# A change to a kernel

A Trainium2 kernel in raw Bass. Each change is traced through the code before it is run; then its result is given, and at the end why.

## The inputs

From the reference program:

~~~python
D_MODEL = 1024
BATCH = 1
SEQ = 512
DEPTH = 1
DEC_BATCH = 8
DEC_SEQ = 4
PAST_LEN = 4096
PAGE_SIZE = 128
N_BRANCH = 4
BRANCH_W = D_MODEL // N_BRANCH
GDN_H = 4
GDN_DK = 64
GDN_DV = BRANCH_W // GDN_H
HG_H = 4
HG_DK = 64
HG_DV = BRANCH_W // HG_H
SSD_H = 8
SSD_P = BRANCH_W // SSD_H
SSD_N = 64
SSD_G = 2
ML_H = 4
ML_DK = 64
ML_DV = BRANCH_W // ML_H
CONV_K = 4
CHUNK = 64
D_FF = -(-8 * D_MODEL // (3 * 256)) * 256
EPS = 1e-6
NEG = -1e30
GDN_CONV_W = 2 * GDN_H * GDN_DK + GDN_H * GDN_DV
SSD_CONV_W = SSD_H * SSD_P + 2 * SSD_G * SSD_N
IN_SPLITS = (GDN_CONV_W, GDN_H * GDN_DV, GDN_H, GDN_H,
             HG_H * HG_DK, HG_H * HG_DK, HG_H * HG_DV, HG_H * HG_DV,
             SSD_H * SSD_P, SSD_CONV_W, SSD_H,
             ML_H * ML_DK, ML_H * ML_DK, ML_H * ML_DV, ML_H * ML_DV, ML_H, ML_H,
             N_BRANCH * D_MODEL)
kernel_name = 'hybrid_gdn_hgrn2_ssd_mlstm_step'
~~~

The reference program's inputs, by name, type and shape:

~~~text
x_prompt: float32 [1, 512, 1024]
x_sample: float32 [8, 4, 1024]
c_prompt: float32 [1, 1024]
c_sample: float32 [8, 1024]
state_gdn: float32 [1, 8, 4, 64, 64]
state_gdn_conv: float32 [1, 8, 3, 768]
state_hgrn: float32 [1, 8, 4, 64, 64]
state_ssd: float32 [1, 8, 8, 64, 32]
state_ssd_conv: float32 [1, 8, 3, 512]
state_mlstm_c: float32 [1, 8, 4, 64, 64]
state_mlstm_n: float32 [1, 8, 4, 64]
state_mlstm_m: float32 [1, 8, 4]
ada_w: float32 [1, 1024, 6144]
ada_b: float32 [1, 6144]
norm1_w: float32 [1, 1024]
norm2_w: float32 [1, 1024]
w_in: float32 [1, 1024, 7960]
gdn_conv_w: float32 [1, 4, 768]
gdn_conv_b: float32 [1, 768]
gdn_a_log: float32 [1, 4]
gdn_dt_bias: float32 [1, 4]
gdn_norm_w: float32 [1, 64]
hg_lb_logits: float32 [1, 256]
hg_norm_w: float32 [1, 64]
ssd_conv_w: float32 [1, 4, 512]
ssd_conv_b: float32 [1, 512]
ssd_a_log: float32 [1, 8]
ssd_dt_bias: float32 [1, 8]
ssd_d: float32 [1, 8]
ssd_norm_w: float32 [1, 256]
ml_b_i: float32 [1, 4]
ml_b_f: float32 [1, 4]
ml_norm_w: float32 [1, 64]
w_branch: float32 [1, 4, 256, 1024]
w_out: float32 [1, 1024, 1024]
ffn_w_in: float32 [1, 1024, 5632]
ffn_w_out: float32 [1, 2816, 1024]
final_norm_w: float32 [1024]
~~~

## The kernel

This version passes the check below. Parts that the changes do not touch are left out, as marked.

~~~python
from contextlib import ExitStack
import numpy as np
import concourse.bass as bass
from concourse import mybir
F32 = mybir.dt.float32
F32R = mybir.dt.float32r
U32 = mybir.dt.uint32
ALU = mybir.AluOpType
ACT = mybir.ActivationFunctionType
AX = mybir.AxisListType
P = 128
D = 1024
KD = D // P
T = 512
B0, C0, SCR = 5120, 8704, 11264
NB, ND = 8, 4
NS = NB * ND
TA = T + NS
HN = TA // 2
NT = T // P
FF = 2816
KF = FF // P
DK = 64
EPS = 1e-6
BIG = 1e30
R = 4
# ... lines 27 to 34 stand in the diff
BR = [GV, GV + 1, HI, HI + 1, SX, SX + 1, MV, MV + 1]
CONV_G, CONV_S = [0, 1, 2, 3, 4, 5], [18, 19, 20, 21]
R_G, R_S, R_M, NR, R_I, R_B = 4, 32, 64, 96, 96, 100
T_G, T_S, T_M, NCOL = 0, 4, 12, 16
LEVELS = [1, 2, 4, 8, 16, 32]
Y_BANK = [6, 0, 2, 6, 0]
MERGED, MERGED_HI = [0, 1, 2, 3, 6, 7, 8, 9], [14, 15, 16, 17, 28, 29, 4, 5]
GBUF = [10, 11, 24, 25, 20, 21]
Z_TILES = [2 * g + c for g in Z_ORDER for c in range(2)]
LAG = 8
PIECE = KF // 2 * P
M_GATE = len(Z_TILES)
M_WOUT = M_GATE + 4 * KD
M_FFA = M_WOUT + KD
M_FFB = M_FFA + 2 * KF
K_ID, K_B64, K_ONE, K_NEGS, K_RST, K_OWN, K_SGN, K_SUM = 0, 128, 256, 384, 416, 960, 968, 969
K_M64, K_NEG64, K_ID64, K_N = 978, 1362, 1426, 1490
V_ADAB, V_N1, V_N2, V_NF, V_GCW, V_GCB, V_SCW, V_SCB, V_1 = 0, 48, 56, 64, 72, 96, 102, 118, 122
V_SN, V_GN, V_HN, V_MN, V_2 = 122, 124, 125, 126, 127
def host_constants():
    c = np.zeros((P, K_N), np.float32)
    i = np.arange(P)
    c[:, K_ID:K_ID + P] = np.eye(P)
    c[:, K_B64:K_B64 + P] = i[:, None] // DK == i[None] // DK
    c[:, K_ONE:K_ONE + P] = 1
    m, l = i[:, None], i[None]
    for n, s in enumerate(LEVELS):
        c[:, K_M64 + n * DK:K_M64 + (n + 1) * DK] = ((m % DK // (2 * s) == l // (2 * s)) & (m % (2 * s) < s) & (l % (2 * s) >= s))[:, :DK]
    c[:, K_NEG64:K_NEG64 + DK] = np.where(m % DK <= l[:, :DK], 0, -BIG)
    c[:, K_ID64:K_ID64 + DK] = m % DK == l[:, :DK]
    m, l = m[:NS], l[:, :NS]
    c[:NS, K_NEGS:K_NEGS + NS] = np.where((m <= l) & (m // ND == l // ND), 0, -BIG)
    reset = np.ones(TA)
    reset[0:T:DK] = 0
    reset[T::ND] = 0
    c[:, K_RST:K_RST + TA] = reset
    c[:NS, K_OWN:K_OWN + NB] = i[:NS, None] // ND == np.arange(NB)
# ... lines 72 to 152 left out
SEQUENCE += [("mix", _n) for _n in range(EARLY)]
for _n in range(8):
    SEQUENCE += [("ada", _n), ("turn", _n)]
SEQUENCE += [("mix", _n) for _n in range(EARLY, 2 * len(MIX_ORDER))]
# ... lines 157 to 169 left out
def units_through(f):
    return TILE_DONE[2 * MIX_ORDER.index(f // 2) + f % 2]
NEEDS = {
# ... lines 173 to 192 left out
SAMPLE_COSTS = {"g_tokens": 0.9, "g_scale": 1.3, "g_bcast": 0.4, "g_diff": 0.7, "g_decay": 0.34, "g_kk": 0.5, "g_lower": 1.0,
                "g_first": 0.4, "g_t1": 0.3, "g_x": 0.5, "g_xc": 0.3, "g_y": 0.5, "g_upd": 0.8, "g_qk": 0.5, "g_aq": 0.3,
                "g_sk": 0.5, "g_skc": 0.25, "g_u": 2.2, "g_uc": 0.5, "g_ut": 0.4, "g_utc": 3.3, "g_out": 2.2, "g_outc": 0.6,
                "g_state": 2.0, "g_statec": 3.4, "h_qk": 0.4, "h_diag": 0.6, "h_dec": 0.5, "h_sc": 0.42, "h_add": 1.0,
                "h_kd": 0.6, "h_tok": 0.5, "h_tokc": 0.6, "h_out": 2.2, "h_outc": 3.2, "h_state": 2.0, "h_statec": 3.4,
# ... lines 198 to 208 left out
def shared_order(chains):
# ... lines 210 to 215 left out
    split, stage_ = 1, 0
    for e in range(2):
        when[("lo", 0, e)] = 0.0
    left = {c: sum(cost(name, eng, t) + 0.1 for t, name, eng in stages) for c, stages in chains.items()}
    while unit < UNITS or any(at[c] < len(chains[c]) for c in chains):
        best = None
        for c in chains:
            if at[c] >= len(chains[c]):
                continue
            t, name, eng = chains[c][at[c]]
            needs = [when.get(("x", n[1]) if n[0] == "x" else n) for n in NEEDS.get((c, t, name), [])]
            if None in needs:
                continue
            start = max([free[eng], ready[c]] + needs)
            rank = start - WEIGHT * left[c]
            if best is None or rank < best_rank - 1e-9:
                best, best_rank = (start, c, t, name, eng), rank
        if evac:
            start = max(free["act"], evac[0][0])
            if best is None or start <= best[0]:
                best = (start, "x", evac[0][1], "read", "act")
        late, freed = when.get(("s", NT, "s_statec")), when.get(("x", ADA_READ[6]))
        late = max(late, freed + LOADED) if late is not None and freed is not None else None
        if split < (EARLY if late is None else len(mix_tiles)):
            e, side = stage_ // 2, stage_ % 2
            need = ("hi", split, e) if side else ("half", split - 1, e)
            if need in when:
                eng = "dve" if side else "act"
                start = max(free[eng], when[need], late if split >= EARLY else 0.0)
                if best is None or start <= best[0]:
                    best = (start, "x", split, ("lo" if side else "hi") + str(e), eng)
        if unit < UNITS:
            kind, v = SEQUENCE[unit]
            bank = part_ % 2 if kind == "mix" else 0 if kind == "ada" else 1
            needs = [("x", BANK_FREE[(unit, bank)])] if BANK_FREE[(unit, bank)] else []
            if kind == "turn":
# ... lines 252 to 257 stand in the diff
            start = max([free["pe"]] + [when.get(n, 0.0) for n in needs] + ([late + 4.0] if behind and late else []))
            if filler and known:
                for c in chains:
                    if at[c] < len(chains[c]):
                        t, name, eng = chains[c][at[c]]
                        begin = max(free[eng], ready[c]) + (0.0 if eng == "pe" else cost(name, eng, t) + 0.1)
                        if begin < start + FILL:
                            known = False
            if known and (best is None or start < best[0]):
                best = (start, "x", unit, f"part{part_}", "pe")
        start, c, t, name, eng = best
        if c == "x" and name == "read":
            free[eng] = start + 0.5
            when[("x", t + 1)] = free[eng]
            evac.pop(0)
        elif c == "x" and eng != "pe":
            free[eng] = start + 0.7
            when[(name[:2], split, stage_ // 2)] = free[eng] + 0.1
            stage_ += 1
            if stage_ == 4:
                split, stage_ = split + 1, 0
        elif c == "x":
            kind, v = SEQUENCE[t]
            free[eng] = start + {"mix": 1.55, "ada": 0.9, "turn": 0.9}[kind]
            if kind == "mix" and part_ % 2:
                when[("half", v, part_ // 2)] = free[eng] + 0.1
            if (unit, part_) in RESULT:
                evac.append((free[eng] + 0.1, RESULT[(unit, part_)]))
            part_ += 1
            if part_ == PARTS[kind]:
                unit, part_ = unit + 1, 0
        else:
            free[eng] = start + cost(name, eng, t)
            ready[c] = free[eng] + 0.1
            when[(c, t, name)] = ready[c]
            at[c] += 1
            left[c] -= cost(name, eng, t) + 0.1
        out.append((c, t, name, eng))
    while evac:
        out.append(("x", evac.pop(0)[1], "read", "act"))
    return out
def trunk(nc, A, O):
    ctx = ExitStack()
    with ctx:
# ... lines 302 to 306 left out
        ps = ctx.enter_context(nc.psum_tensor("ps", [P, 8, 512], F32))
# ... lines 308 to 332 left out
        twice = [("ring", [P, R, SLOT]),
# ... lines 334 to 336 left out
                 ("high", [P, KD, TA])]
        guards = [nc.sbuf_tensor(name, shape, F32) for name, shape in twice]
        ring, hT, pj, scr, _ = (g.__enter__() for g in guards)
# ... lines 340 to 349 left out
        Q_s, Q_g, Q_h, Q_c = (pj[:, f:f + 2, :].rearrange("k a n -> k (a n)")[:, 0:1024].rearrange("k (p b v) -> k p b v", p=2, b=NB)
                              for f in (SZ, GZ, HG, SB))
# ... lines 352 to 387 left out
        gates = [pj[:, f, :] for f in GBUF] + [Er[:, :], Vr[:, :]]
        def piece(m):
            if m < M_GATE:
                n, e = first["z"] + m // 2, m % 2
                return n, ring[:, n % R, :].rearrange("p (k c) -> p k c", k=KD)[:, :, e * P:(e + 1) * P]
            if m < M_WOUT:
                n, e = first["gate"] + (m - M_GATE) // 2, m % 2
# ... lines 395 to 416 left out
        d_q = {n: sem(f"d_q_{n}") for n in ("gdn", "hgrn", "ssd", "mlstm")}
# ... lines 418 to 420 left out
        w_split_hi, w_split = sem("w_split_hi"), sem("w_split")
        w_done = sem("w_done")
        gate_read = sem("gate_read")
# ... lines 424 to 426 left out
        z_ready = sem("z_ready")
        q_out = {n: sem(f"q_out_{n}") for n in ("ssd", "gdn", "hgrn", "mlstm")}
# ... lines 429 to 448 left out
        gdn = Chain(gdn_s, [s for t in (PRE, *PAIRS) for s in gdn_stages(t)])
        hgrn = Chain(hgrn_s, [s for t in (PRE, *PAIRS) for s in hgrn_stages(t)])
# ... lines 451 to 458 left out
        phases = [("ada1", 8), ("window", len(MIX_ORDER) + 16), ("z", len(Z_ORDER)), ("gate", 16), ("wout", 4), ("ffa", 22), ("ffb", 16)]
# ... lines 460 to 463 left out
        counts = dict(phases)
        window, last_unit, load_of = [("ada1", n) for n in range(8)], {}, {}
        for u, (kind, v) in enumerate(SEQUENCE):
            if kind == "mix" and v % 2 == 0:
                load_of[("mixer", v // 2)] = len(window)
                window.append(("mixer", v // 2))
            if kind == "mix":
                last_unit[("mixer", v // 2)] = RESULT[(u, 3)]
            if kind == "ada":
                for e in range(2):
                    load_of[("ada2", 2 * v + e)] = len(window)
                    window.append(("ada2", 2 * v + e))
# ... lines 476 to 484 left out
        def _(sp):
# ... lines 486 to 492 left out
            def load(kind, slot, idx):
                full = ring[:, slot, :]
                if kind in ("ada1", "ada2", "mixer", "z", "wout"):
                    src = kp({"ada1": "ada_w", "ada2": "ada_w", "mixer": "w_in", "z": "w_in", "wout": "w_out"}[kind])
                    if kind in ("mixer", "z"):
                        c0 = GROUP_COLS[(MIX_ORDER if kind == "mixer" else Z_ORDER)[idx]]
# ... lines 499 to 508 left out
                elif kind == "ffa":
                    dst = full.rearrange("p (k e c) -> p k e c", k=KD, e=2)
                    for e in range(2):
                        sp.dma_start(dst[:, :, e, :], kp("ffn_w_in")[:, :, bass.ds(idx * P + e * FF, P)]).then_inc(w_in_slot[slot], 16)
                else:
                    dst = full[:, 0:11 * P].rearrange("p (k c) -> p k c", c=P)
                    e, d = idx
                    for k0, k1 in ((0, 6), (6, 11)):
                        sp.dma_start(dst[:, k0:k1, :], kp("ffn_w_out")[:, 11 * e + k0:11 * e + k1, bass.ds(d * P, P)]).then_inc(w_in_slot[slot], 16)
            def vectors():
                rows = lambda a, n: A[a].rearrange("o (r c) -> (o r) c", c=P)
                for name, at, n in (("ada_b", V_ADAB, 48), ("norm1_w", V_N1, 8), ("norm2_w", V_N2, 8),
                                    ("gdn_conv_b", V_GCB, 6), ("ssd_conv_b", V_SCB, 4)):
                    sp.dma_start(vrow[at:at + n, 0, :], rows(name, n)).then_inc(d_vec, 16)
                sp.dma_start(vrow[V_NF:V_NF + 8, 0, :], A["final_norm_w"].rearrange("(r c) -> r c", c=P)).then_inc(d_vec, 16)
                sp.dma_start(vrow[V_GCW:V_GCW + 24, 0, :], A["gdn_conv_w"].rearrange("o k (r c) -> (o k r) c", c=P)).then_inc(d_vec, 16)
                sp.dma_start(vrow[V_SCW:V_SCW + 16, 0, :], A["ssd_conv_w"].rearrange("o k (r c) -> (o k r) c", c=P)).then_inc(d_vec, 16)
                sp.dma_start(vrow[0:2, 1, :], rows("ssd_norm_w", 2)).then_inc(d_vec, 16)
                for n, name in enumerate(("gdn_norm_w", "hg_norm_w", "ml_norm_w")):
                    for h in range(2):
                        sp.dma_start(vrow[2 + n:3 + n, 1, h * DK:(h + 1) * DK], A[name]).then_inc(d_vec, 16)
                sp.dma_start(hrow[0:1, 256:264], A["ssd_d"]).then_inc(d_vec, 16)
                sp.dma_start(hrow[0:1, 0:256], A["hg_lb_logits"]).then_inc(d_vec, 16)
            def slot_of(kind, idx):
                return (first[kind] + idx) % R
            for idx in range(counts["ada1"]):
                if idx == R:
                    vectors()
                if idx >= R:
                    sp.wait_ge(w_used, idx - R + 1)
                load("ada1", slot_of("ada1", idx), idx)
            sp.wait_ge(zeroed, 1)
            for at, c0, w in ((R_G, C_GA, 4), (R_S, C_DT, 8), (R_M, C_MF, 4), (R_B, C_GB, 4), (R_I, C_MI, 4)):
                sp.dma_start(wsm[:, :, at:at + w], kp("w_in")[:, :, c0:c0 + w]).then_inc(d_wsm, 16)
            for at, name, c in ((R_G, "gdn_dt_bias", 0), (R_S, "ssd_dt_bias", 0), (R_M, "ml_b_f", 0),
                                (R_G, "gdn_a_log", 1), (R_S, "ssd_a_log", 1), (R_M, "ml_b_i", 2)):
# ... lines 545 to 551 stand in the diff
                if held == "ada1":
                    sp.wait_ge(w_used, hidx + 1)
                else:
                    sp.wait_ge(x_done, last_unit[(held, hidx)] + 1)
                load(kind, n % R, idx)
                if n == 11:
                    pre.after(sp, 0, "xc7")
                    sp.dma_start(x_out, part(0, KD * TA)).then_inc(d_xout, 16)
                    sp.dma_start(s_hist[0:3 * NB, :], A["state_ssd_conv"][0].rearrange("b k c -> (b k) c")).then_inc(d_hist, 16)
                    pre.after(sp, 0, "norm1")
                    sp.wait_ge(d_xout, 16)
                    sp.dma_start(g_hist[0:3 * NB, :], A["state_gdn_conv"][0].rearrange("b k c -> (b k) c")).then_inc(d_hist, 16)
                if n == 14:
                    for p in range(2):
                        for q in range(2):
                            at, h = slice(q * DK, (q + 1) * DK), 2 * p + q
                            for Qx, name, d in ((Q_g, "state_gdn", "gdn"), (Q_h, "state_hgrn", "hgrn")):
                                sp.dma_start(Qx[at, p], A[name][0, :, h].rearrange("b k v -> k b v")).then_inc(d_q[d], 16)
                            sp.dma_start(Q_n[at, p, :], A["state_mlstm_n"][0, :, h].rearrange("b k -> k b")).then_inc(d_q["mlstm"], 16)
                    for g in range(2):
                        for j in range(4):
                            sp.dma_start(Qs(Q_s)[g * DK:(g + 1) * DK, j], A["state_ssd"][0, :, 4 * g + j].rearrange("b n v -> n b v")).then_inc(d_q["ssd"], 16)
            rest.after(sp, NT, "s_statec")
            for p in range(2):
                for q in range(2):
                    sp.dma_start(Q_c[q * DK:(q + 1) * DK, p], A["state_mlstm_c"][0, :, 2 * p + q].rearrange("b k v -> k b v")).then_inc(d_q["mlstm"], 16)
            stored_at = [0]
            def store(dst, src):
                sp.dma_start(dst, src).then_inc(stored, 16)
                stored_at[0] += 16
            def heads(dst, S):
                for p in range(2):
                    for q in range(2):
                        store(dst[2 * p + q], S[q * DK:(q + 1) * DK, p])
            def qheads(dst, S, name):
                for p in range(2):
                    for q in range(2):
                        sp.dma_start(dst[:, 2 * p + q].rearrange("b k v -> k b v"), S[q * DK:(q + 1) * DK, p]).then_inc(q_out[name], 16)
            def lift_weights(d):
                if d >= 2:
                    sp.wait_ge(lin_done, 4 * (d - 1))
                sp.dma_start(wb_slot[d % 2], A["w_branch"][0].rearrange("n (k p) c -> p (n k) c", p=P)[:, :, d * P:(d + 1) * P]).then_inc(d_wb[d % 2], 16)
            for g in range(2):
                for j in range(4):
                    sp.dma_start(O[13][0, :, 4 * g + j].rearrange("b n v -> n b v"), Qs(Q_s)[g * DK:(g + 1) * DK, j]).then_inc(q_out["ssd"], 16)
                    store(O[5][0, 0, 4 * g + j], S_s[g * DK:(g + 1) * DK, j])
            gdn.after(sp, NT, "g_statec")
            qheads(O[10][0], Q_g, "gdn")
# ... lines 600 to 606 stand in the diff
                load("gate", slot_of("gate", idx), idx)
                if idx == 1:
                    hgrn.after(sp, PAIRS[-1], "h_outc1")
                    lift_weights(0)
                    rest.after(sp, NT, "m_normc")
                    lift_weights(1)
                    qheads(O[15][0], Q_c, "mlstm")
                if idx in (2, 3, 4):
                    out, S = ((4, S_h), (2, S_g), (7, S_c))[idx - 2]
                    if idx == 3:
                        gdn.after(sp, PAIRS[-1], "g_outc11")
                    heads(O[out][0, 0], S)
                if idx in (5, 6):
                    p = idx - 5
                    for q in range(2):
                        store(O[16][0, :, 2 * p + q].rearrange("b k -> k b"), Q_n[q * DK:(q + 1) * DK, p, :])
                        store(O[8][0, 0, 2 * p + q].unsqueeze(1), S_n[q * DK:(q + 1) * DK, p, 0:1])
                if idx == 7:
                    store(O[9][0].rearrange("o h -> h o"), MTr[R_M:R_M + 4, T - 1:T])
                    store(O[17][0].rearrange("b h -> h b"), MTr[R_M:R_M + 4, T + ND - 1:TA:ND])
                    sp.dma_start(part(0, KD * TA), x_out).then_inc(d_xin, 16)
                if idx >= 8 and idx % 2 == 0:
                    lift_weights(idx // 2 - 2)
            for idx in range(R):
                sp.wait_ge(w_split, M_GATE + 2 * (counts["gate"] - R + idx) + 2)
                load("wout", slot_of("wout", idx), idx)
                if idx % 2 == 0:
                    lift_weights(6 + idx // 2)
            for idx in range(R):
                sp.wait_ge(w_split, M_WOUT + 2 * idx + 2)
                load("ffa", slot_of("ffa", idx), idx)
            with sp.Fori(0, 4) as i:
                for r in range(R):
                    sp.wait_ge(w_split, i * (2 * R) + (M_FFA + 2 * r + 2))
                    load("ffa", slot_of("ffa", r), i * R + (R + r))
            for idx in range(5 * R, counts["ffa"]):
                sp.wait_ge(w_split, M_FFA + 2 * (idx - R) + 2)
                load("ffa", slot_of("ffa", idx), idx)
            for idx in range(R):
                sp.wait_ge(w_split, M_FFB - 2 * (R - idx) + 2)
                load("ffb", slot_of("ffb", idx), (idx % 2, idx // 2))
            with sp.Fori(0, 3) as i:
                for r in range(R):
                    sp.wait_ge(w_split, i * R + (M_FFB + r + 1))
# ... lines 651 to 657 left out
            for name, n in (("ssd", 8), ("gdn", 4), ("hgrn", 4), ("mlstm", 4)):
                sp.wait_ge(q_out[name], 16 * n)
# ... lines 660 to 679 left out
        def _(pe):
# ... lines 681 to 697 left out
            for d in range(KD):
# ... lines 699 to 705 left out
                for h in range(2):
                    last = mm(ps[:, 4 + h, 0:HN], ones, hT[:, d, h * HN:(h + 1) * HN], d == 0, d == KD - 1)
# ... lines 708 to 715 left out
            def sum_squares(d, n):
                pe.wait_ge(squared, n + d + 1)
                for h in range(2):
                    last = mm(ps[:, 4 + h, 0:HN], ones, pair_buf[d % 2][:, h * HN:(h + 1) * HN], d == 0, d == KD - 1)
# ... lines 720 to 724 left out
            def unit_part(u, part_):
# ... lines 726 to 729 left out
                if kind == "mix":
# ... lines 731 to 734 left out
                    for k in range(4 * e, 4 * e + 4):
                        if v == 0 and h == 0:
                            pe.wait_ge(h_split, k + 2)
                        c = slice(h * HN, (h + 1) * HN)
                        last = three(ps[:, bank, 0:HN], wh[:, k % 4, :], wl[:, k % 4, :], h_hi[:, k, c], h_lo[:, k, c], k == 0, k == KD - 1)
# ... lines 740 to 858 left out
            def gdn_pe():
# ... lines 860 to 864 left out
                for n in range(4):
                    gdn.begin(pe, PRE, f"g_l2_{n}")
                    for h in range(2):
                        last = mm(ps[:, 4 + h, 0:HN], b64, part(544 * n, TA)[:, h * HN:(h + 1) * HN])
# ... lines 869 to 1126 left out
            def rest_pe():
                rest.begin(pe, PRE, "s_w")
                pe.wait_ge(h_split, KD + 1)
                for h in range(2):
                    c = slice(h * HN, (h + 1) * HN)
                    for k in range(KD):
                        last = three(ps[:, 2 + h, 0:HN], wsm_hi[:, k, :], wsm_lo[:, k, :], h_hi[:, k, c], h_lo[:, k, c], k == 0, k == KD - 1)
# ... lines 1134 to 1148 left out
                for t in range(NT + 1):
# ... lines 1150 to 1161 left out
                    for r in blocks_of(t):
                        for g in range(2):
                            mm(ps[r, 2 + g, 0:l], pj[half(g), SB, tok(r)], pj[half(g), SC, tok(r)])
                    tr(ps[0:w, 2, 128:256], pj[:, SB, c])
# ... lines 1166 to 1202 left out
                    pe.wait_ge(d_q["ssd"], 128)
# ... lines 1204 to 1222 left out
                for t in range(NT + 1):
# ... lines 1224 to 1257 left out
                    else:
                        rest.begin(pe, t, "m_out")
                        pe.wait_ge(d_q["mlstm"], 128)
# ... lines 1261 to 1286 left out
            def product(m, bank, hi, lo, start=True, stop=True, at=None, tiles_split=None, tiles=act_split):
                pe.wait_ge(w_split, (m if at is None else at) + 1)
                wh, wl = parts(m)
                n = len(hi)
                for k in range(n):
                    if tiles_split is not None:
                        pe.wait_ge(tiles, tiles_split + k + 1)
                    for h in range(2):
                        c = slice(h * HN, (h + 1) * HN)
                        o = ps[:, bank + h, 0:HN]
# ... lines 1297 to 1299 left out
                last.then_inc(w_done, 1)
            h_parts = [h_hi[:, k, :] for k in range(KD)], [h_lo[:, k, :] for k in range(KD)]
            for k in range(M_WOUT + LAG):
                if k < M_WOUT:
                    if k >= 2:
                        pe.wait_ge(gate_read, k - 1)
                    product(k, 2 * (k % 2), *h_parts)
                if 2 <= k < 6:
                    n = k - 2
                    mid.begin(pe, 0, f"o_ss{n}")
                    for f in range(2):
                        for h in range(2):
                            last = mm(ps[:, 4 + 2 * f + h, 0:HN], ones if n == 2 else b64, rms[n][f][:, h * HN:(h + 1) * HN])
                    last.then_inc(mid_s, 1)
                if k >= M_GATE + LAG:
                    j = k - M_GATE - LAG
# ... lines 1316 to 1322 left out
                    for h in range(2):
                        for kk in range(2):
                            last = mm(ps[:, 4 + 2 * (j % 2) + h, 0:HN], wb_slot[d % 2][:, 2 * n + kk, :],
                                      pj[:, BR[2 * n + kk], h * HN:(h + 1) * HN], kk == 0, kk == 1)
# ... lines 1327 to 1347 left out
            pe.wait_ge(w_split, M_FFA + 2)
            for k in range(KD):
                pe.wait_ge(act_split, KD + 2 + k)
                for e in range(2):
                    wh, wl = parts(M_FFA + e)
                    for h in range(2):
                        c = slice(h * HN, (h + 1) * HN)
                        last = three(ps[:, 4 * e + h, 0:HN], wh[:, k, :], wl[:, k, :], h_hi[:, k, c], h_lo[:, k, c], k == 0, k == KD - 1)
                    if k == KD - 1:
                        last.then_inc(w_done, 1)
# ... lines 1358 to 1400 left out
        def _(act):
            pre.begin(act, 0, "silc")
            act.wait_ge(d_c, 32)
            act.activation(ctok(pj)[0:NB + 1, :], ctok(pj)[0:NB + 1, :], ACT.Silu).then_inc(pre_s, 1)
            def ada_out(b):
                act.activation(ada_rows[:, b * 512:(b + 1) * 512], ps[:, (2, 3, 6, 7)[b], :], ACT.Copy)
            for d in range(KD):
# ... lines 1408 to 1410 left out
                pre.begin(act, 0, f"xc{d}")
                act.activation(xT0[:, d, 0:T], ps[:, 0, :], ACT.Copy)
                act.activation(xT0[:, d, T:TA], ps[:, 1, 0:NS], ACT.Copy)
                act.drain().then_inc(pre_s, 1)
            act.wait_ge(w_used, KD)
            ada_out(3)
            def rsqrt(chain, name, dst, src, scale):
                chain.begin(act, 0, name)
                act.wait_ge(zeroed, 2)
                act.activation(dst, src, ACT.Ln, scale=scale, bias=colp[:, 3:4])
                act.drain()
                act.activation(dst, dst, ACT.Exp, scale=-0.5)
                act.drain().then_inc(chain.sem, 1)
            two = lambda b: b.rearrange("p (h n) -> p h n", h=2)
            rsqrt(pre, "rs1", two(rstd[:, :]), ps[:, 4:6, 0:HN], 1.0 / D)
            def weights_high(i, e):
                raw, _ = mix_weights(i, e)
                n = load_of[("mixer", i // 2)]
                landed(act, n % R, n)
                if i and e == 0:
                    act.wait_ge(x_half, i)
                elif i:
                    act.wait_ge(x_done, TILE_DONE[i - 1])
                act.activation(mix_hi(e), raw, ACT.Copy).then_inc(x_split_hi, 1)
            for e in range(2):
                weights_high(0, e)
            pre.begin(act, 0, "norm1")
            act.wait_ge(normed, 1)
            act.activation(h_hi[:, :, T:TA], hT[:, :, T:TA], ACT.Copy).then_inc(h_split_hi, 1)
            for k in range(KD):
                act.wait_ge(normed, k + 2)
                act.activation(h_hi[:, k, 0:T], hT[:, k, 0:T], ACT.Identity, bias=mod[:, k, 0:1]).then_inc(h_split_hi, 1)
            act.drain().then_inc(pre_s, 1)
            def read_group(g):
                act.wait_ge(x_done, g + 1)
                u, part_ = READ_OF[g]
# ... lines 1447 to 1454 stand in the diff
                else:
                    c0 = 16 + 4 * v
                    act.activation(mod[:, c0:c0 + 4, :].rearrange("p c b -> p (c b)"), ps[:, 1, 0:36], ACT.Copy).then_inc(x_read, 1)
            def gdn_act():
                for n, f in enumerate(CONV_G):
                    gdn.begin(act, PRE, f"g_silu{n}")
                    act.activation(pj[:, f, :], g_acc[:, 544 * (n % 2):544 * (n % 2 + 1)], ACT.Silu).then_inc(gdn_s, 1)
                    yield
                for n in range(4):
                    gdn.begin(act, PRE, f"g_l2r{n}")
                    x = part(2176 + 544 * n, TA)
                    act.activation(two(x), ps[:, 4:6, 0:HN], ACT.Ln, bias=colp[:, 3:4])
                    act.drain()
                    act.activation(x, x, ACT.Exp, scale=-0.5).then_inc(gdn_s, 1)
                    yield
                for t in PAIRS:
                    w, n4 = (P, 512) if t < NT else (NS, 4 * NS)
                    gdn.begin(act, t, "g_decay")
                    act.activation(gD[0:w, 0:n4], gD[0:w, 0:n4], ACT.Exp).then_inc(gdn_s, 1)
                    yield
                    gdn.begin(act, t, "g_t1")
                    act.activation(gT[0:w, 0:n4], ps[0:w, 4, 0:n4], ACT.Copy).then_inc(gdn_s, 1)
                    yield
                    for n in levels_of(t)[1:]:
                        gdn.begin(act, t, f"g_xc{n}")
                        act.activation(gX[0:w, 0:n4], ps[0:w, 4, 0:n4], ACT.Copy).then_inc(gdn_s, 1)
                        yield
                    gdn.begin(act, t, "g_skc")
                    if t < NT:
                        act.activation(g_w[:, 0:256], ps[:, 4, P:P + 256], ACT.Copy)
                        act.activation(g_sk.rearrange("k (j b x) -> k b j x", j=2, b=2),
                                       ps[:, 4:6, :].rearrange("k b (a x) -> k b a x", x=P)[:, :, 0:4:3, :], ACT.Copy)
                        act.drain().then_inc(gdn_s, 1)
                    else:
                        act.activation(g_sk[:, 0:2 * w], ps[:, 4, 0:2 * w], ACT.Copy).then_inc(gdn_s, 1)
                    yield
            def hgrn_act():
# ... lines 1492 to 1502 left out
                for m in range(2):
                    act.activation(pj[:, HQ + m, :], pj[:, HQ + m, :], ACT.Silu)
# ... lines 1505 to 1527 left out
            def rest_act():
                rest.begin(act, PRE, "s_whi")
                act.wait_ge(d_wsm, 80)
                act.activation(wsm_hi, wsm, ACT.Copy).then_inc(rest_s, 1)
# ... lines 1532 to 1535 left out
                act.activation(two(Vr[0:32, :]), ps[R_I:P, 2:4, 0:HN], ACT.Sigmoid)
# ... lines 1537 to 1540 left out
                act.drain()
                act.activation(ln, e, ACT.Ln, bias=1.0)
                act.drain().then_inc(rest_s, 1)
                yield
                rest.begin(act, PRE, "s_rexp")
                act.activation(Er[0:NR, :], Er[0:NR, :], ACT.Exp)
                act.activation(RK(scr), RK(scr), ACT.Exp)
                act.activation(Vr[R_M:NR, :], MTr[R_M:NR, :], ACT.Exp, scale=-1.0)
                act.drain().then_inc(rest_s, 1)
                yield
                for n, f in enumerate(CONV_S):
                    rest.begin(act, PRE, f"s_silu{n}")
                    act.activation(pj[:, f, :], s_acc[:, 544 * (n % 2):544 * (n % 2 + 1)], ACT.Silu).then_inc(rest_s, 1)
                    yield
                for name, n in (("s_decay", 8), ("m_decay", 4)):
                    for t in range(NT + 1):
                        w, l = (P, DK) if t < NT else (NS, NS)
                        rest.begin(act, t, name)
                        act.activation(bD[0:w, 0:n * l], bD[0:w, 0:n * l], ACT.Exp).then_inc(rest_s, 1)
                        yield
            gens = {"g": gdn_act(), "h": hgrn_act(), "s": rest_act()}
            for chain, t, name, engine in order:
                if engine == "act" and chain == "x" and name == "read":
                    read_group(t)
                elif engine == "act" and chain == "x":
                    weights_high(t, int(name[-1]))
                elif engine == "act":
                    next(gens[chain])
            def high(m, at=None, n_at=None):
                n, src = piece(m)
                landed(act, n % R, n if n_at is None else n_at)
                if m >= 2:
                    act.wait_ge(w_done, (m if at is None else at) + (-1))
                hi, _ = parts(m)
                act.activation(hi, src, ACT.Copy).then_inc(w_split_hi, 1)
            rest.after(act, NT, "m_normc")
# ... lines 1577 to 1586 stand in the diff
                    act.wait_ge(lin_read, k - len(gates) + 1)
                act.activation(two(gates[k % len(gates)]), ps[:, 2 * (k % 2):2 * (k % 2) + 2, 0:HN], ACT.Sigmoid).then_inc(gate_read, 1)
# ... lines 1589 to 1606 stand in the diff
                        act.activation(two(rms[n][f]), ps[:, 4 + 2 * f:6 + 2 * f, 0:HN], ACT.Ln,
                                       scale=1.0 / (P if n == 2 else DK), bias=colp[:, 3:4])
                    act.drain().then_inc(mid_s, 1)
                    for f in range(2):
# ... lines 1611 to 1626 stand in the diff
            for d in range((4 * KD - 4 - LAG) // 4, 6):
                merged_high(d)
            act.wait_ge(lin_done, 4 * KD - 3)
            merged_high(6)
            merged_high(7)
            for j in range(KD):
                high(M_WOUT + j + 2)
            rsqrt(mid, "rs2", two(rstd[:, :]), ps[:, 4:6, 0:HN], 1.0 / D)
            act.wait_ge(normed, KD + 2)
            act.activation(h_hi[:, :, T:TA], hT[:, :, T:TA], ACT.Copy).then_inc(high_done, 1)
            for k in range(KD):
                act.wait_ge(normed, KD + k + 3)
                act.activation(h_hi[:, k, 0:T], hT[:, k, 0:T], ACT.Identity, bias=mod[:, 24 + k, 0:1]).then_inc(high_done, 1)
            def ff_act(i, r, last=False):
                e = r % 2
                m = M_FFA + 2 * ((r + 1) % R) if not last else M_FFB
                for q in range(2):
                    at = i * 2 + (M_FFA + 2 + q)
                    high(m + q, at=at, n_at=i + (first["ffa"] + 1) if not last else None)
                    if q == 0:
                        act.wait_ge(w_done, i * 2 + (M_FFA + 1))
                        act.wait_ge(lin_read, i + (4 * KD - 1))
                        act.activation(two(pair_buf[e][:, :]), ps[:, 2 * e:2 * e + 2, 0:HN], ACT.Silu).then_inc(tile_read, 1)
            with act.Fori(0, KF // R) as i:
                for r in range(R):
                    ff_act(i * R + r, r)
            ff_act(KF - 2, 0)
            for k in range(8):
                act.activation(f_hi[k], pj[:, 8 + k, :], ACT.Copy).then_inc(act_hi, 1)
            ff_act(KF - 1, 1, last=True)
            mid.after(act, 0, "ffac")
            for k in range(8, KF):
                act.activation(f_hi[k], pj[:, 8 + k, :], ACT.Copy).then_inc(act_hi, 1)
            with act.Fori(0, 3) as i:
                for r in range(R):
                    high(M_FFB + (2 + r) % R, at=i * R + (M_FFB + 2 + r), n_at=i * R + (first["ffb"] + 2 + r))
            for q in range(2):
                high(M_FFB + 14 + q)
            rsqrt(mid, "rs3", two(rstd[:, :]), ps[:, 4:6, 0:HN], 1.0 / D)
# ... lines 1666 to 1671 left out
        def _(dve):
# ... lines 1673 to 1764 left out
            two = lambda b: b.rearrange("p (h n) -> p h n", h=2)
# ... lines 1766 to 1788 left out
            def rest_pre():
# ... lines 1790 to 1796 left out
                ts(two(z), ps[0:NR, 2:4, 0:HN], colp[0:NR, 0:1], cst[0:NR, K_SGN:K_SGN + 1], ADD, MUL)
# ... lines 1798 to 1817 left out
                cp(two(iv[R_M:NR, :]), ps[R_I:P, 2:4, 0:HN])
# ... lines 1819 to 1947 left out
            def gdn_samples_dve():
# ... lines 1949 to 2005 left out
                gdn.begin(dve, t, "g_statec")
# ... lines 2007 to 2089 left out
            def hgrn_dve():
                yield from hgrn_pre()
                for t in PAIRS:
# ... lines 2093 to 2169 left out
                    hgrn.begin(dve, t, "h_statec")
# ... lines 2171 to 2308 left out
                        yield
            gens = {"g": gdn_dve(), "h": hgrn_dve(), "s": rest_dve()}
            for chain, t, name, engine in order:
                if engine == "dve" and chain == "x":
                    weights_low(t, int(name[-1]))
                elif engine == "dve":
                    next(gens[chain])
            mid.begin(dve, 0, "mod2")
            gdn.after(dve, PAIRS[-1], "g_outc11")
            hgrn.after(dve, PAIRS[-1], "h_outc1")
            rest.after(dve, NT, "m_normc")
            dve.wait_ge(x_read, GROUPS)
            tt(mod[:, 16:48, :], mod[:, 16:48, :], ada_bias(16, 48), ADD)
            done(mid)
            def low(m, at=None):
                _, src = piece(m)
                hi, lo = parts(m)
                dve.wait_ge(w_split_hi, (m if at is None else at) + 1)
                dve.tensor_tensor(lo, src, hi.bitcast(F32), SUB).then_inc(w_split, 1)
            for m in range(3):
                low(m)
            for n in range(4):
                gate_t = (GZ, HG, SZ, MO)[n]
                mid.begin(dve, 0, f"o_sq{n}")
                if n == 2:
                    dve.wait_ge(z_ready, 2)
                for f in range(2):
                    o = pj[:, BR[2 * n + f], :]
                    if n == 2:
                        tt(o, o, pj[:, gate_t + f, :], MUL)
                    dve.tensor_tensor(rms[n][f], o, o, MUL)
                done(mid)
                low(n + 3)
            for n in range(4):
                gate_t = (GZ, HG, SZ, MO)[n]
                dve.wait_ge(rms_ready, n + 1)
                for f in range(2):
# ... lines 2346 to 2362 stand in the diff
            for k in range(4 * KD):
                if M_GATE + k + LAG + 1 < M_WOUT + 2:
                    low(M_GATE + k + LAG + 1)
                dve.wait_ge(lin_done, k + 1)
                dve.wait_ge(gate_read, M_GATE + k + 1)
                lift = ps[:, 4 + 2 * (k % 2):6 + 2 * (k % 2), 0:HN]
                gate_t = two(gates[k % len(gates)])
                out = merged_t(pj, k // 4)
                if k % 4 == 0:
                    dve.tensor_tensor(two(out), gate_t, lift, MUL).then_inc(lin_read, 1)
                    dve.drain()
                else:
                    dve.tensor_tensor(two(Rr[:, :]), gate_t, lift, MUL).then_inc(lin_read, 1)
                    dve.drain()
                    dve.tensor_tensor(out, out, Rr[:, :], ADD)
                    dve.drain()
                    if k % 4 == 3:
                        dve.drain().then_inc(merged, 1)
                if k % 4 == 0 and k >= 8:
                    merged_low(k // 4 - 2)
            mid.begin(dve, 0, "upc")
            done(mid)
            merged_low(6)
            merged_low(7)
            dve.wait_ge(d_xin, 16)
            def residual(pieces, d, c0):
                par = d % 2
                dve.wait_ge(w_done, pieces)
                gt = mod[:, c0 + d, :]
                n1 = T - HN
                dve.scalar_tensor_tensor(out=xT[:, d, 0:HN], in0=ps[:, 2 * par, 0:HN], scalar=gt[:, 0:1], in1=xT[:, d, 0:HN], op0=MUL, op1=ADD)
                dve.scalar_tensor_tensor(out=xT[:, d, HN:T], in0=ps[:, 2 * par + 1, 0:n1], scalar=gt[:, 0:1], in1=xT[:, d, HN:T], op0=MUL, op1=ADD)
                m = Rr[:, 0:NS].rearrange("p (b t) -> p b t", t=ND)
                tt(m, ps[:, 2 * par + 1, n1:HN].rearrange("p (b t) -> p b t", t=ND), gt[:, 1:9].unsqueeze(2).to_broadcast([P, NB, ND]), MUL)
                dve.tensor_tensor(xT[:, d, T:TA], xT[:, d, T:TA], Rr[:, 0:NS], ADD)
                dve.drain().then_inc(tile_read, 1)
# ... lines 2399 to 2402 left out
            for d in range(KD):
                low(M_WOUT + d + 2)
# ... lines 2405 to 2419 left out
            def ff_dve(i, r, last=False):
                e = r % 2
                m = M_FFA + 2 * ((r + 1) % R) if not last else M_FFB
                low(m, at=i * 2 + (M_FFA + 2))
                low(m + 1, at=i * 2 + (M_FFA + 3))
                dve.wait_ge(tile_read, i + (tiles_before["ffa"] + 1))
                dve.wait_ge(w_done, i * 2 + (M_FFA + 2))
                out = pj[:, 8 + i, :] if isinstance(i, int) else pj[:, bass.ds(i + 8, 1), :].rearrange("p o n -> p (o n)")
                dve.tensor_tensor(two(out), two(pair_buf[e][:, :]), ps[:, 4 + 2 * e:6 + 2 * e, 0:HN], MUL).then_inc(lin_read, 1)
# ... lines 2429 to 2442 left out
            for d in range(KD):
                if d < KD - 1:
                    low(M_FFB + 2 * d + 2)
                    low(M_FFB + 2 * d + 3)
# ... lines 2447 to 2501 left out
~~~

## The check

Each version is built for the chip and then run in the instruction-level simulator with its race detector on. The run must end, and the outputs must be finite and agree with the reference within bounds. A version can fail by a data race, a semaphore race, a deadlock, NaN or inf, wrong values, a read of memory that it has not written, or a refusal by the build. The simulator fills memory that was never written with NaN and refuses most reads of bytes that still belong to an earlier tile. The race detector takes semaphore waits and drains, with what follows from them, as order. Queue order serves between TensorE's matmuls and transposes, except in the row-tile case below; on another engine it does not order a compute instruction's write after an earlier compute instruction's read, whatever the distance. It also counts as data races, when nothing orders them, two engines on one PSUM bank and 32-partition quadrant, reads included; two matmuls from different row tiles of one tiling mode into one bank and quadrant; and two Pool instructions in which different Q7 cores both read or both write the same 16 partitions, the cores being counted from each operand's start partition. A wait on an engine's compute instruction covers its earlier compute instructions. Most reads of SBUF or PSUM bytes last written under another tensor's name are refused, padding included.

## Change 1, to the kernel above

~~~diff
--- before.py
+++ after.py
@@ -27,8 +27,8 @@
 SLOT = 2048
 MIX_ORDER = [0, 1, 2, 9, 10, 4, 5, 6, 11, 12, 13]
 EARLY = 2 * len(MIX_ORDER)
-MIX_ORDER += [8, 14]
-Z_ORDER = [3, 7]
+MIX_ORDER += [8, 14, 3, 7]
+Z_ORDER = []
 GROUP_COLS = [0, 256, 512, 768, 1032, 1288, 1544, 1800, 2056, 2312, 2568, 2832, 3088, 3344, 3600]
 C_GB, C_GA, C_DT, C_MI, C_MF, C_GATE = 1024, 1028, 2824, 3856, 3860, 3864
 GQ, GK, GV, GZ, HQ, HF, HI, HG, SZ, SX, SB, SC, MQ, MK, MV, MO = 0, 2, 4, 6, 8, 10, 12, 14, 16, 18, 20, 21, 22, 24, 26, 28
@@ -252,6 +252,8 @@
                 needs.append(("x", ADA_READ[v]))
             if kind == "mix":
                 needs.append(("lo", v, part_ // 2))
+                if v >= EARLY and MIX_ORDER[v // 2] in (3, 7):
+                    needs.append(("g", NT, "g_statec") if MIX_ORDER[v // 2] == 3 else ("h", NT, "h_statec"))
             behind = kind == "mix" and v >= EARLY
             filler = unit >= EARLY
             known = all(n in when for n in needs) and not (behind and late is None)
@@ -545,7 +547,7 @@
                 w = A[name].shape[1]
                 sp.dma_start(colp[at:at + w, c:c + 1], A[name].rearrange("o h -> h o")).then_inc(d_row, 16)
             sp.dma_start(hrow[64:68, 0:NB * 5:5], A["state_mlstm_m"][0].rearrange("b h -> h b")).then_inc(d_st, 16)
-            loads = window + [("z", n) for n in range(counts["z"])]
+            loads = window
             for n in range(8, len(loads)):
                 kind, idx = loads[n]
                 held, hidx = loads[n - R]
@@ -600,7 +602,7 @@
             hgrn.after(sp, NT, "h_statec")
             qheads(O[12][0], Q_h, "hgrn")
             for idx in range(counts["gate"]):
-                if idx < 2:
+                if idx < R:
                     sp.wait_ge(x_done, TILE_DONE[EARLY + 2 * idx + 1])
                 else:
                     sp.wait_ge(w_split, 2 * idx - 2)
@@ -1447,8 +1449,8 @@
                 kind, v = SEQUENCE[u]
                 if kind == "mix":
                     f, h = 2 * MIX_ORDER[v // 2] + v % 2, part_ % 2
-                    if f == SZ:
-                        act.wait_ge(q_out["ssd"], 128)
+                    if f in (SZ, GZ, HG):
+                        act.wait_ge(*{SZ: (q_out["ssd"], 128), GZ: (q_out["gdn"], 64), HG: (q_out["hgrn"], 64)}[f])
                     act.activation(pj[:, f, h * HN:(h + 1) * HN], ps[:, h, 0:HN], ACT.Copy).then_inc(x_read, 1)
                 elif kind == "ada":
                     act.activation(rstd[:, 0:512], ps[:, 0, :], ACT.Copy).then_inc(x_read, 1)
@@ -1577,10 +1579,6 @@
             high(0)
             hgrn.after(act, PAIRS[-1], "h_outc1")
             high(1)
-            def z_out(m):
-                act.wait_ge(w_done, m + 1)
-                act.wait_ge(q_out[("gdn", "hgrn")[m // 2]], 64)
-                act.activation(two(pj[:, Z_TILES[m], :]), ps[:, 2 * (m % 2):2 * (m % 2) + 2, 0:HN], ACT.Copy).then_inc(gate_read, 1)
             def gate_out(k):
                 act.wait_ge(w_done, M_GATE + k + 1)
                 if k >= len(gates):
@@ -1589,18 +1587,17 @@
             def merged_high(d):
                 act.wait_ge(merged, d + 1)
                 act.activation(m_hi[d], merged_t(pj, d), ACT.Copy).then_inc(act_hi, 1)
-            for z in (SZ, SZ + 1):
+            act.drain()
+            for z in (SZ, SZ + 1, GZ, GZ + 1, HG, HG + 1):
                 act.activation(pj[:, z, :], pj[:, z, :], ACT.Silu).then_inc(z_ready, 1)
-            act.drain()
             for z in (MO, MO + 1):
                 act.activation(pj[:, z, :], pj[:, z, :], ACT.Sigmoid).then_inc(z_ready, 1)
-            for m in range(M_GATE + 2):
+            for m in range(6):
                 n = m - 2
                 high(m + 2)
-                if m < M_GATE:
-                    z_out(m)
-                else:
-                    gate_out(m - M_GATE)
+                if m == GBUF.index(SB):
+                    act.wait_ge(q_out["mlstm"], 64)
+                gate_out(m)
                 if n >= 0:
                     mid.begin(act, 0, f"o_rs{n}")
                     for f in range(2):
@@ -1611,16 +1608,10 @@
                         act.activation(rms[n][f], rms[n][f], ACT.Exp, scale=-0.5)
                     act.drain().then_inc(rms_ready, 1)
             act.drain()
-            high(M_GATE + 4)
-            gate_out(2)
-            for z in (GZ, GZ + 1, HG, HG + 1):
-                act.activation(pj[:, z, :], pj[:, z, :], ACT.Silu).then_inc(z_ready, 1)
-            for k in range(3, 4 * KD):
-                if k == GBUF.index(SB):
-                    act.wait_ge(q_out["mlstm"], 64)
+            for k in range(6, 4 * KD):
                 if k == len(GBUF):
                     act.wait_ge(branch_ready, 1)
-                high(M_GATE + k + 2)
+                high(k + 2)
                 gate_out(k)
                 if k >= LAG + 4 and (k - LAG) % 4 == 0 and k < 4 * KD - 3:
                     merged_high((k - LAG) // 4 - 1)
@@ -2346,17 +2337,16 @@
                     o = pj[:, BR[2 * n + f], :]
                     wn = (V_GN, V_HN, V_SN + f, V_MN)[n]
                     stt(o, o, vt[:, wn:wn + 1], rms[n][f], MUL, MUL)
-                low(n + 7)
+                if n + 7 <= LAG + 1:
+                    low(n + 7)
             for n in range(4):
                 gate_t = (GZ, HG, SZ, MO)[n]
                 if n != 2:
-                    dve.wait_ge(z_ready, (6, 8, 2, 4)[n])
+                    dve.wait_ge(z_ready, (4, 6, 2, 8)[n])
                     for f in range(2):
                         o = pj[:, BR[2 * n + f], :]
                         tt(o, o, pj[:, gate_t + f, :], MUL)
                 dve.drain().then_inc(branch_ready, 1)
-            low(11)
-            low(12)
             def merged_low(d):
                 dve.wait_ge(act_hi, d + 1)
                 dve.tensor_tensor(m_lo[d], merged_t(pj, d), m_hi[d].bitcast(F32), SUB).then_inc(act_split, 1)
~~~

### Trace

1. Hunks in order.
- Orders: `MIX_ORDER += [8, 14, 3, 7]`, `Z_ORDER = []`. Hence `Z_TILES = []`, M_GATE = 0 (was 4), M_WOUT = 32, M_FFA = 40; the window holds 15 + 16 entries and 8 mix tiles come late.
- Planner: late mix units of groups 3 and 7 need `g_statec` or `h_statec`.
- SP: `loads = window`.
- SP: gate loads 0..3 wait on `x_done`; later ones wait on `w_split`.
- ACT `read_group`: GZ and HG wait on q_out gdn and hgrn.
- ACT: `z_out` removed.
- ACT: drain moved ahead of the Silus; GZ and HG join them; the loop of six runs `high(m + 2)` and `gate_out(m)`, with the q_out mlstm wait at m = 4.
- ACT: `high(M_GATE + 4)`, `gate_out(2)` and the later Silus removed; the k loop starts at 6 with `high(k + 2)`.
- DVE: `low(n + 7)` under `if n + 7 <= LAG + 1`; z_ready thresholds (4, 6, 2, 8); `low(11)` and `low(12)` removed.

2. Ring slots. Phases before the gate: 8 + 31 + 0 = 39, and formerly 8 + 29 + 2 = 39, so slots are unmoved. Window entries 8..18 are mixers 0..10, 19..34 are ada2, 35..38 are mixers 11..14. Gate load 0 (n = 39) replaces entry 35, mixer 11, tiles 22 and 23. The wait is `TILE_DONE[EARLY + 2 * idx + 1]`: tiles 23, 25, 27, 29 for idx 0..3. That covers the four late mixers, and 29 is the last of 30 tiles.

3. Gate loads from idx 4 on. Load idx replaces gate idx − 4, whose pieces are now 2(idx − 4) and the next, so w_split 2·idx − 6 would be enough. The line asks for `2 * idx - 2`. Can the stricter count block? Idx 4 asks for 6, pieces 0..5, held by gate loads 0..2, already issued. Idx 8 asks for 14, pieces up to 13, gate 6. Idx 15 asks for 28, piece 27, gate 13. Each load depends only on earlier gate loads, so this wait alone closes no cycle.

4. Late tiles of GZ and HG. Could `act.wait_ge` on q_out gdn block the engine whose work `g_statec` needs? The planner adds `("g", NT, "g_statec")` to the part's needs, and its read enters `evac` only after the part. Stages that lead to `g_statec` therefore stand earlier in `order`. SP reaches `qheads(O[10][0], Q_g, "gdn")` after the load loop, whose last held entry is 34, an ada2 load, so no late mixer is awaited there. Four DMAs of 16 give 64, the threshold. No cycle here.

5. z_ready. The increments run SZ 1 and 2, GZ 3 and 4, HG 5 and 6, MO 7 and 8. DVE asks for GZ 4, HG 6, SZ 2 (at o_sq2) and MO 8. All agree. The earlier `act.drain()` stands between the ACT copies into these tiles and the in-place Silu on the same engine.

6. Gate buffers are now written sooner. `gate_out(0)` to `gate_out(3)` write pj 10, 11, 24, 25; ACT has already passed `rest.after(act, NT, "m_normc")` and `hgrn.after(act, PAIRS[-1], "h_outc1")`. Tiles 20 and 21 hold Q_c until the mlstm store, and `if m == GBUF.index(SB)` gives m = 4 with the wait for 64. Where `rms` lies is left out, so an alias with these buffers cannot be tested.

7. ACT's sequence of highs. Before the loop: `high(0)`, `high(1)`. Loop m = 0..5: `high(2)` to `high(7)`. The increment is `act.activation(hi, src, ACT.Copy).then_inc(w_split_hi, 1)`, so w_split_hi stands at 8 when that loop ends. Next comes `for k in range(6, 4 * KD)`: at k = 6, `if k == len(GBUF)` is 6 == 6, so `act.wait_ge(branch_ready, 1)` runs first and `high(8)` only afterwards. `high(9)` follows at k = 7.

8. DVE's sequence of lows. `for m in range(3)` gives 0..2; the o_sq loop gives `low(n + 3)`, 3..6; the rms loop gives `low(n + 7)` where n + 7 <= 9. LAG is 8, so n = 0, 1, 2 give `low(7)`, `low(8)`, `low(9)`. `branch_ready` is first incremented after that whole loop, in the next `for n in range(4)`.

9. Can `low(8)` be met? It executes `dve.wait_ge(w_split_hi, (m if at is None else at) + 1)` with m = 8, so it waits for 9.
- `low(7)` waits for 8, which ACT has supplied.
- `low(8)` needs `high(8)`, which on ACT stands behind `act.wait_ge(branch_ready, 1)`.
- The first `branch_ready` increment on DVE stands behind `low(8)`.

Both queues are strict FIFO by the Trainium skill's page on the PSUM buffer, and a semaphore wait holds what follows it. The cycle is closed: ACT awaits branch_ready 1, DVE awaits w_split_hi 9.

10. Is there another source for either count? The printed increments of `w_split_hi` are those of `high`, and of `branch_ready` the one in DVE's loop. The ACT lines between the first loop and the k loop are fully printed: one `act.drain()`. The old code fits this reading: ACT passed `high(8)` and then `high(9)` to `high(11)` at k = 3, 4, 5 before the wait, while DVE ran only to `low(10)` before the increment, leaving 11 and 12 for after it. The new numbering shifts ACT's highs before the wait back by four (last 11 becomes 7) but DVE's lows only by one (last 10 becomes 9).

11. Do ACT and DVE get that far? PE runs product(0) to product(5) with gate_read counts 1 to 4 supplied by `gate_out`. At its k = 2..5 it supplies o_ss0 to o_ss3, after DVE's o_sq stages. ACT's o_rs0 to o_rs3 at m = 2..5 bring rms_ready to 4. `high(7)` waits for w_done 6, which product(5) gives, and product(5) waits for w_split 6, `low(5)`. DVE then does rms n = 0, `low(7)`, rms n = 1 and stops at `low(8)`. SP's idx 4 load waits for w_split 6, also met, so gate 4 (pieces 8 and 9) is loaded; data is not the obstacle.

12. A further fault behind it: DVE's k = 0 trip calls `low(M_GATE + k + LAG + 1)` = `low(9)`, a second time. From there w_split would run one ahead, and `product(10)` waiting for 11 would be released before `low(10)` writes its low half. That would be a data race between DVE's write and PE's read, but it lies after the wait at `low(8)` and is never reached.

13. Weighing. The cycle between `branch_ready` 1 and `w_split_hi` 9 comes from fixed counts and queue order, so it holds on every schedule; the repeated `low(9)` comes later. The slot waits, z_ready counts and q_out waits close. The remaining doubt is an unseen alias with `rms`, which could raise a race earlier. The forecast is a deadlock of ACT and DVE at the start of the gate phase.

Verdict before the run: it deadlocks (chance of passing: 2 in 100).

### Result

The version deadlocked.

~~~text
DeadlockException: Deadlock detected!
simulate(): machine quiescent with 7 timeline(s) still parked — deadlock:
  Core 0: DVE waits for ACT, ACT waits for DVE.
  The program has branches, so an instruction said to be still to come may never run.
  Core 0: DVE is stuck at I-11227 (TensorTensor, kernel.py:2318): w_split_hi (Sem118) is 8 and must be >= 9. ACT I-9444 (Activation, kernel.py:1577) would add 1, but comes 1 instruction after I-9443, where ACT is stuck; 51 more instructions would add to it.
  Core 0: ACT is stuck at I-9443 (EventSemaphore, just before kernel.py:1577): branch_ready (Sem137) is 0 and must be >= 1. DVE I-11245 (Drain, just before kernel.py:1666) would add 1, but comes 14 instructions after I-11227, where DVE is stuck; 3 more instructions would add to it.
  Core 0: PL is stuck at I-11965 (EventSemaphore, just after kernel.py:680): barrier_Pool_Activation_PE_DVE_SP_gather (Sem96) is 0 and must be >= 4. SP I-11962 (Drain) would add 1, but comes 123 instructions after I-301, where SP is stuck; 3 more instructions would add to it.
  Core 0: SP is stuck at I-301 (DMACopy, kernel.py:510): w_split (Sem119) is 8 and must be >= 10. DVE I-11227 (TensorTensor, kernel.py:2318) would add 1, but DVE is stuck at it; 60 more instructions would add to it.
  Core 0: PE is stuck at I-5340 (EventSemaphore, just before kernel.py:684): gate_read (Sem121) is 6 and must be >= 7. ACT I-9446 (Activation, kernel.py:1586) would add 1, but comes 3 instructions after I-9443, where ACT is stuck; 25 more instructions would add to it.
~~~

## Trying a fix

Step 9 found this cycle: DVE waits in `low(8)` for `w_split_hi` 9 and has 8, while ACT waits for `branch_ready` 1 ahead of `high(8)`. `high(8)` must precede that wait. Step 12's repeated `low(9)` also needs mending: the rms loop must end at `low(8)`.

~~~diff
--- before.py
+++ after.py
@@ -1610,7 +1610,7 @@
             act.drain()
             for k in range(6, 4 * KD):
+                high(k + 2)
                 if k == len(GBUF):
                     act.wait_ge(branch_ready, 1)
-                high(k + 2)
                 gate_out(k)
                 if k >= LAG + 4 and (k - LAG) % 4 == 0 and k < 4 * KD - 3:
@@ -2338,5 +2338,5 @@
                     wn = (V_GN, V_HN, V_SN + f, V_MN)[n]
                     stt(o, o, vt[:, wn:wn + 1], rms[n][f], MUL, MUL)
-                if n + 7 <= LAG + 1:
+                if n + 7 <= LAG:
                     low(n + 7)
             for n in range(4):
~~~

`high(8)` needs only `w_done` 7 and gate load 4, neither behind `branch_ready`, so `low(8)` completes and DVE reaches its increment. `gate_out(6)`, the first write to `Er`, still follows the wait. DVE's loops then run lows 0 to 8 and 9 to 33 once each, and `product(8)` finds `w_split` 9. The load waits keep their order. The risk is an alias or count in left-out lines beyond the old stop; a pass is likely. Chance of passing: 82 in 100.

The patched version passed the check.

The pass confirms that the cycle is gone; the patched version was not run on a chip. The patch cures it: the `branch_ready` wait still precedes `gate_out(6)`, and nothing of the change is given up. Neither hunk was tested alone. The try calls that the first write to `Er`, but `act.activation(Er[0:NR, :], Er[0:NR, :], ACT.Exp)` comes earlier; `gate_out(6)` is the first gate write to `Er`. The try's "`high(8)` must precede that wait" is too strict: by the code, placing `low(8)` after the `branch_ready` loop would also break the cycle (not run).

## Why change 1 failed

The deciding rule is from the Trainium skill's PSUM page: ScalarE and VectorE queues are strict FIFO, so a held wait also holds the increment that the other engine needs.

Before the change ACT issued `high(8)` to `high(11)` ahead of its wait, and DVE needed only `low(10)` ahead of its first increment.

The wait counts are the code's, so a chip would hang too (not run).

The trace in hindsight. The forecast of a deadlock was right, and steps 7 to 9 decided it.

Step 12's repeated `low(9)` is a real second fault by the code, but no run reached it. The patched version lacks it, because its rms loop ends at `low(8)`. With the swap alone that loop would have stopped at `low(9)`, since `high(9)` follows the wait.

Step 6 left open where `rms` lies. The pass of the patched version shows that no alias with the gate buffers raised a race in that order.

To carry over. When a change renumbers pieces shared by two in-order engines, list the last piece that the producer issues before each wait on the consumer. Check that, ahead of the increment which that wait needs, the consumer asks for no piece beyond it. Check also that each piece is still issued exactly once across the loops.
